# A change to a kernel

A Trainium2 kernel in raw Bass. Each change is traced through the code before it is run; then its result is given, and at the end why.

## The inputs

From the reference program:

~~~python
D_MODEL = 1024
BATCH = 1
SEQ = 512
DEPTH = 1
FOX_HEADS = 4
FOX_HEAD_DIM = D_MODEL // 16
RET_HEADS = 4
RET_HEAD_DIM = D_MODEL // 16
GDN_HEADS = 4
GDN_HEAD_DIM = D_MODEL // 8
FOX_WIDTH = FOX_HEADS * FOX_HEAD_DIM
RET_WIDTH = RET_HEADS * RET_HEAD_DIM
GDN_WIDTH = GDN_HEADS * GDN_HEAD_DIM
D_MIX = FOX_WIDTH + RET_WIDTH + GDN_WIDTH
Q_BLOCK = 128
RET_CHUNK = 128
GDN_CHUNK = 64
CONV_WIDTH = 4
RET_ANGLE_BASE = 10000.0
N_GROUPS = 4
EXPERTS_PER_GROUP = 8
TOP_K_EXPERTS = 2
EXPERT_FF = D_MODEL // 4
NORM_EPS = 1e-6
IN_SPLITS = (FOX_WIDTH, FOX_WIDTH, FOX_WIDTH, FOX_HEADS,
             RET_WIDTH, RET_WIDTH, RET_WIDTH, RET_WIDTH,
             GDN_WIDTH, GDN_WIDTH, GDN_WIDTH, GDN_WIDTH, GDN_HEADS, GDN_HEADS)
D_IN = sum(IN_SPLITS)
kernel_name = "hybrid_fox_retnet_gdn_hmoe"
F32 = jnp.float32
~~~

The reference program's inputs, by name, type and shape:

~~~text
x: float32 [1, 512, 1024]
norm1_w: float32 [1, 1024]
w_in: float32 [1, 1024, 3852]
fox_forget_bias: float32 [1, 4]
gdn_conv_w: float32 [1, 4, 1536]
gdn_a_log: float32 [1, 4]
gdn_dt_bias: float32 [1, 4]
gdn_norm_w: float32 [1, 128]
w_out: float32 [1, 1024, 1024]
norm2_w: float32 [1, 1024]
router_group_w: float32 [1, 1024, 4]
router_group_b: float32 [1, 4]
router_expert_w: float32 [1, 1024, 32]
router_expert_b: float32 [1, 4, 8]
expert_w1: float32 [1, 4, 8, 1024, 256]
expert_w3: float32 [1, 4, 8, 1024, 256]
expert_w2: float32 [1, 4, 8, 256, 1024]
final_norm_w: float32 [1024]
~~~

## The kernel

This version passes the check below. Parts that the changes do not touch are left out, as marked.

~~~python
from contextlib import ExitStack
import math
import numpy as np
import concourse.bass as bass
from concourse import mybir
F32 = mybir.dt.float32
F32R = mybir.dt.float32r
BF16 = mybir.dt.bfloat16
I32 = mybir.dt.int32
U32 = mybir.dt.uint32
ACT = mybir.ActivationFunctionType
ALU = mybir.AluOpType
AX_X = mybir.AxisListType.X
P = 128
D = 1024
S = 512
T = S // P
KC = D // P
HK = KC // 2
NH = 4
HD = 64
GW = NH * P
EPS = 1e-6
NG = 4
EG = 8
NE = NG * EG
FF = 256
CAP = 64
PAIRS = NE // 2
NEG = -1e30
LEVELS = 6
HB = P // 2
FQ, FK, FV, FFG = 0, 256, 512, 768
RQ, RK, RV, RG = 772, 1028, 1284, 1540
GQ, GK, GV, GZ, GA, GB = 1796, 2308, 2820, 3332, 3844, 3848
WMAX = 260
GROUPS = [("n", "zb", GZ + 260, 260), ("n", "fv", FV, 260),
# ... lines 38 to 41 left out
GIDX = {g[1]: i for i, g in enumerate(GROUPS)}
NIN = len(GROUPS)
NOUT = 4
GR_IN = 2 * NIN
GR = GR_IN + 2 * NOUT
AFTER = {g: [] for g in range(GR_IN)}
for _i in range(NIN):
    AFTER[2 * _i + 1].append(("evac", _i))
AFTER[3].append(("gates",))
AFTER[5].append(("gcum",))
AFTER[6] += [("vt", 0), ("vt", 1)]
AFTER[8] += [("vt", 2), ("vt", 3)]
AFTER[9].append(("sq", 0, 0))
AFTER[11].append(("sq", 0, 1))
AFTER[12].append(("ss", 0))
AFTER[13].append(("sq", 1, 0))
AFTER[15].append(("sq", 1, 1))
AFTER[16] += [("ss", 1), ("kt",)]
AFTER[17] += [("prep", 0), ("prep", 1)]
AFTER[18].append(("xt", 0))
for _i in range(LEVELS):
    AFTER[18 + _i].append(("lv", 0, _i))
AFTER[24] += [("fin", 0), ("prep", 2), ("prep", 3)]
AFTER[25].append(("xt", 1))
for _i in range(LEVELS - 1):
    AFTER[25 + _i].append(("lv", 1, _i))
AFTER[26].append(("silu",))
AFTER[29] += [("lv", 1, LEVELS - 1), ("fin", 1)]
FOX = [(u // T, u % T) for u in range(NH * T)]
KSTEPS = len(FOX) + 2
WS = {3 * n: n for n in range(1, T)}
OO = {3 * n + 1: n for n in range(T)}
RS = {2: (0, 0), 3: (0, 2), 8: (2, 0), 9: (2, 2)}
RO = {4: 0, 5: 1, 10: 2, 11: 3}
MT = [0, 1, 4, 5, 6, 7, 2, 3]
PW = [S - j * P for j in range(T)]
POFF = [sum(PW[:j]) for j in range(T)]
def tensor_orders():
    a, b = [("par",)] + [("xT", t, i) for t in range(T) for i in range(2)], []
    for g in range(GR_IN):
        if g % 2 == 0:
            kind = GROUPS[g // 2][0]
            a += [("y", g // 2, n) for n in range(T if kind == "n" else 2)]
        for task in AFTER[g]:
            if task[0] == "vt":
                b.append(task)
            elif task[0] == "gcum":
                b.append(task)
            elif task[0] == "ss":
                b.append(task)
            elif task[0] == "kt":
                b += [("kt", h) for h in range(NH)]
            elif task[0] == "prep":
                b += [(n, task[1]) for n in ("bB", "KK", "QK")]
            elif task[0] == "xt":
                b += [("XT", 2 * task[1]), ("XT", 2 * task[1] + 1)]
            elif task[0] == "lv":
                _, pr, lv = task
                b += [("Y", 2 * pr, lv), ("Y", 2 * pr + 1, lv)]
                if lv:
                    b += [("UT", 2 * pr, lv), ("UT", 2 * pr + 1, lv)]
                b += [("Xp" if lv < LEVELS - 1 else "Up", 2 * pr + i, lv) for i in range(2)]
            elif task[0] == "fin":
                for t in (2 * task[1], 2 * task[1] + 1):
                    b += [("wT", t), ("u0", t)]
    b += [("rT", i) for i in range(4)]
    for k in range(KSTEPS):
        if k < 16:
            a.append(("fS", k))
        if 1 <= k <= 16:
            a.append(("fT", k - 1))
        if k >= 2:
            a.append(("fO", k - 2))
        if k in WS:
            b.append(("wS", WS[k]))
        if k in OO:
            b.append(("o", OO[k]))
            if OO[k] < T - 1:
                b.append(("Sp", OO[k]))
        if k in RS:
            n, j0 = RS[k]
# ... lines 123 to 130 left out
ORDER_A, ORDER_B = tensor_orders()
BANK = {}
# ... lines 133 to 143 left out
CONST = {}
# ... lines 145 to 150 left out
NCONST = _at
NSTAY = CONST["tri"][0]
def constant_table():
    c = np.zeros((P, NCONST), np.float32)
    def put(name, v):
        a, n = CONST[name]
        c[:, a:a + n] = np.asarray(v, np.float32).reshape(P, n)
    r = np.arange(P)
    row, col = r[:, None], r[None, :]
    put("tri", row <= col)
    put("rankm", row < col)
    put("ident", row == col)
    put("strict", row < col)
    put("ones", np.ones((P, P)))
    bits = np.concatenate([np.where(col > row, NEG, 0.0), row == col], 1).astype(np.float32).view(np.uint32) >> 16
    put("negmask", bits.astype(np.uint16).view(np.float32))
    blk = row // HB * HB + np.arange(HB)[None, :]
    put("nM1", -((row % 2 == 0) & (blk == row + 1)).astype(np.float32))
    put("id64", row == blk)
    lv = []
    for n in range(LEVELS - 1):
        b = 2 << n
        lv.append(-((row // (2 * b) == blk // (2 * b)) & (row % (2 * b) >= b) & (blk % (2 * b) < b)).astype(np.float32))
    put("nM", np.stack(lv, 1))
    dm = []
    for h in range(NH):
        rel = np.arange(S)[None, :] - row
        dm.append(np.where(rel >= 0, np.exp(np.maximum(rel, 0) * math.log1p(-(2.0 ** (-5 - h)))), 0.0) * HD ** -0.5)
    put("dm", np.stack(dm, 1))
    lin = (np.arange(HD // 2, dtype=np.float32) / np.float32(HD // 2 - 1)).astype(np.float32)
    inv = (np.float32(1.0) / np.power(np.float32(10000.0), lin).astype(np.float32)).astype(np.float32)
    pos = (np.arange(T)[None, :] * P + row).astype(np.float32)
    ang = (pos[:, :, None] * inv[None, None, :]).astype(np.float32).astype(np.float64)
    put("cos", np.cos(ang))
    put("sin", np.sin(ang))
    put("iota", np.tile(np.arange(CAP), (P, 1)))
    put("tok1", pos + 1)
    put("thr", np.tile(np.arange(8) * CAP, (P, 1)))
    put("desc", np.tile(NE - np.arange(NE), (P, 1)))
    put("gdesc", np.tile(NG - np.arange(NG), (P, 1)))
    put("eps", np.full((P, 1), EPS))
    put("eps128", np.full((P, 1), EPS * P))
    return c
def build(nc, consts, x, n1w, w_in, foxb, convw, alog, dtb, gnw, w_out, n2w, rgw, rgb, rew, reb,
          ew1, ew3, ew2, fnw, out):
    KB = 1024
    BASE = 16512
# ... lines 198 to 200 left out
    RM = R2 + 29 * KB
    R7 = RM + 16 * KB
    R8 = R7 + 12 * KB
    R9 = R8 + 12 * KB
    R5 = R9 + 20 * KB
    R4 = R5 + 8 * KB
    R3 = R4 + 20 * KB
    with ExitStack() as ctx:
        def at(name, shape, offset, dt=F32):
            return nc.alloc_sbuf_tensor_at(name, shape, dt, offset=BASE + offset)
        def sem(name):
            return ctx.enter_context(nc.semaphore(name))
        arena = ctx.enter_context(nc.sbuf_tensor("arena", [P, (229344 - BASE) // 4 - 16], F32))
        CT = at("CT", [P, NCONST], C0)
        def const(name, *dims):
            a, n = CONST[name]
            v = CT[:, a:a + n]
            return v if not dims else v.rearrange(dims[0], **dims[1])
        tri, ident, strict = const("tri"), const("ident"), const("strict")
        maskb = const("negmask").bitcast(BF16)
        ones, eps = const("ones"), const("eps")
# ... lines 222 to 228 left out
        PDT = at("PDT", [P, 4], q0 + 32)
        PAL = at("PAL", [P, 4], q0 + 64)
        PFB = at("PFB", [P, 4], q0 + 96)
        PRB = at("PRB", [P, NG + NE], q0 + 128)
        PCW = at("PCW", [P, 4, 12], q0 + 288)
        PGN = at("PGN", [P, P], q0 + 480)
# ... lines 235 to 242 left out
        X0 = at("X0", [P, T, D], RM)
        mix = at("mix", [P, T, D], RM)
        rq = at("rq", [P, T, 256], R7)
        rk = at("rk", [P, T, 256], R7 + 4 * KB)
# ... lines 247 to 250 left out
        fkT = at("fkT", [P, 2, S], R8 + 4 * KB)
        fv = at("fv", [P, T, 256], R8 + 8 * KB)
        cB8 = at("cB8", [P, NH, S], R9)
        n1b = at("n1b", [P, D], R9 + 12 * KB)
        PW48 = at("PW48", [4 * 12, P], R9)
        rqs = at("rqs", [P, 16], q0 - 64)
        junk = at("junk", [P, D], R9 + 8 * KB)
        cacc = [at(f"cacc{i}", [P, S], R9 + (8 + 2 * i) * KB) for i in range(2)]
        vS = [at(f"vS{i}", [P, S], R9 + (12 + 2 * i) * KB) for i in range(2)]
        nrm = [at(f"nrm{i}", [P, S], R4 + 2 * i * KB) for i in range(4)]
        rtmp = [at(f"rtmp{i}", [P, T, NH, 32], R9 + (8 + 2 * i) * KB) for i in range(4)]
        Sx = [at(f"Sx{i}", [P, S], R9 + (8 + 2 * i) * KB) for i in range(2)]
        Pf = [at(f"Pf{i}", [P, S], R9 + (12 + 2 * i) * KB) for i in range(2)]
        PT = [at(f"PT{i}", [P, T, P], R9 + (16 + 2 * i) * KB) for i in range(2)]
        small = at("small", [P, 1024], R9 + 16 * KB)
        attnT = at("attnT", [P, T, NH, P], R5)
        def pair(name, slot):
            return [at(f"{name}{i}", [P, NH, P], R4 + (slot * 2 + i) * 2 * KB) for i in range(2)]
        Nm, Xm, Um, Ym, Dm = (pair(n, i) for i, n in enumerate(("Nm", "Xm", "Um", "Ym", "Dm")))
        two = lambda a: a.rearrange("p (a b) n -> p a b n", a=2)
        gB = [two(Ym[0]), two(Ym[1])] + [mix[:, 2 * i:2 * i + 2, 0:256].rearrange("p a (b n) -> p a b n", b=2) for i in range(2)]
        def compact(a, n):
            return a.rearrange("p h n -> p (h n)")[:, n * NH * HB:(n + 1) * NH * HB].rearrange("p (h n) -> p h n", h=NH)
        Xc, Uc, Yc = [compact(a, 0) for a in Xm], [compact(a, 1) for a in Xm], [compact(a, 0) for a in Ym]
        UP, DN = slice(0, HB), slice(HB, P)
        rqT = at("rqT", [P, 2, S], R4)
        rkT = at("rkT", [P, 2, S], R4 + 4 * KB)
        retP = [at("retP0", [P, sum(PW)], R4 + 8 * KB), at("retP1", [P, sum(PW)], R1)]
        St = at("St", [P, NH, P], R4 + 18 * KB)
        qT = at("qT", [P, NH, S], R3)
        kT = at("kT", [P, NH, S], R3 + 8 * KB)
        vb = at("vb", [P, T, NH, P], R3 + 16 * KB)
        kbg = at("kbg", [P, T, NH, P], R3 + 24 * KB)
# ... lines 284 to 292 left out
        def sml(a, n):
            return small[:, a:a + n]
        GAB = sml(0, 32).rearrange("p (t n) -> p t n", t=T)
        FFT = sml(32, 16).rearrange("p (t n) -> p t n", t=T)
# ... lines 297 to 303 left out
        ssk, ssq, rks, br, bgr, etr = (sml(512 + 16 * i, 16) for i in range(6))
        pb = [ctx.enter_context(nc.psum_tensor(f"bank{i}", [P, 512], F32)) for i in range(8)]
# ... lines 306 to 317 left out
        sq_done = sem("sq_done"); root_done = sem("root_done"); ss_read = sem("ss_read"); kt_done = sem("kt_done")
# ... lines 319 to 327 left out
        def psum(name):
            return pb[BANK[name][0]]
        def vb4(name, r=slice(0, P)):
            return psum(name)[r, 0:NH * HB].rearrange("p (h n) -> p h n", h=NH)
        def wait_full(e, name):
            b, n = BANK[name]
            e.wait_ge(full[b], n + 1)
        def wait_read(e, name):
            b, n = BANK[name]
            e.wait_ge(free[b], n + 1)
        def release(ins, name):
            return ins.then_inc(free[BANK[name][0]], 1)
        tcol = {"v0": 8, "v1": 10, "k0": 4, "k1": 6, "q0": 0, "q1": 2}
        CONVN = {"v0": 0, "v1": 2, "k0": 4, "k1": 6, "q0": 8, "q1": 10}
# ... lines 342 to 371 left out
        TG = at("TG", [P, T, PAIRS, 4], R3 + 38 * KB)
# ... lines 373 to 392 left out
        cbd = nc.dram_tensor("cbd", [2, NH * T, P], F32, kind="Internal")
        h2d = nc.dram_tensor("h2d", [S, D], F32, kind="Internal")
        yd = nc.dram_tensor("yd", [2 * S, D], F32, kind="Internal")
# ... lines 396 to 414 left out
        LAST = [(0, 1), (2, 3), (4, 7), (5, 6)]
        acc_done = sem("acc_done")
        ssf_done = sem("ssf_done"); fin_done = sem("fin_done")
        def third(p, u):
            return p * (6 if u % 3 == 0 else 5) + u // 3
# ... lines 420 to 432 left out
        def col(a, q):
            return a[:, bass.ds(q, 1)] if not isinstance(q, int) else a[:, q:q + 1]
        block = ctx.enter_context(nc.Block())
        @block.sync
        def _(sp):
# ... lines 438 to 443 left out
            def granule(g):
                if g >= 3:
                    sp.wait_ge(wlo_done, g - 2)
                if g < GR_IN:
                    _, _, c0, w = GROUPS[g // 2]
                    src = w_in[0]
                else:
                    c0, w = 256 * ((g - GR_IN) // 2), 256
                    src = w_out[0]
                k0 = (g % 2) * HK * P
                sp.dma_start(raw[g % 3][:, :, 0:w],
                             src[k0:k0 + HK * P, c0:c0 + w].rearrange("(c p) n -> p c n", p=P)
                             ).then_inc(raw_full[g % 3], 16)
            for g in range(3):
                granule(g)
            sp.dma_start(CT[:, NSTAY:], consts[:, NSTAY:]).then_inc(s_const2, 16)
            for dst, src in ((PDT[:, :], dtb[0:1, :].broadcast_to([P, 4])),
                             (PAL[:, :], alog[0:1, :].broadcast_to([P, 4])),
                             (PFB[:, :], foxb[0:1, :].broadcast_to([P, 4])),
                             (PRB[:, 0:NG], rgb[0:1, :].broadcast_to([P, NG])),
                             (PRB[:, NG:], reb.rearrange("a g e -> a (g e)").broadcast_to([P, NE])),
                             (PGN[:, :], gnw[0:1, :].broadcast_to([P, P]))):
                sp.dma_start(dst, src).then_inc(s_par, 16)
            def columns_out():
                sp.wait_ge(cum_done, 2)
                sp.dma_start(cbd.ap()[0].rearrange("n p -> p n"), c8,
                             allow_slow_non_contiguous=True).then_inc(s_bw, 16)
                sp.dma_start(cbd.ap()[1].rearrange("n p -> p n"), cum[:, 0:16],
                             allow_slow_non_contiguous=True).then_inc(s_bw, 16)
            def rows_in():
                sp.wait_ge(s_bw, 32)
                sp.dma_start(cB8[:, :, :].rearrange("p h n -> p (h n)"), cbd.ap()[0:1].rearrange("o n p -> o (n p)").broadcast_to([P, NH * S])
                             ).then_inc(s_cB, 16)
                for t in range(T):
                    sp.dma_start(gB[t], cbd.ap()[1:2, NH * t:NH * (t + 1), :].rearrange("o (a b) n -> o a b n", a=2).broadcast_to([P, 2, 2, P])).then_inc(s_gB, 16)
            sp.wait_ge(zero_set, 1)
            for g in range(3, GR_IN + 4):
                granule(g)
                if g == 11:
                    columns_out()
                if g == 12:
# ... lines 485 to 494 left out
            def load_w1(u):
                sp.dma_start(w1[u % 4][:, :, :], w1v[u]).then_inc(w1_full[u % 4], 16)
            def load_w3(u):
                sp.dma_start(w3[u % 3][:, :, :], w3v[u]).then_inc(w3_full[u % 3], 16)
            def load_w2(u):
                sp.dma_start(w2[u % 3][:, :, :], w2v[u]).then_inc(w2_full[u % 3], 16)
# ... lines 501 to 529 left out
            with sp.Fori(0, n) as p:
                for u in range(PAIRS - 3):
                    U = p * PAIRS + u
# ... lines 533 to 560 left out
        def _(pe):
            order = {0: list(ORDER_A), 1: list(ORDER_B)}
            def begin(name):
                b, n = BANK[name]
                assert order[b // 4].pop(0) == name, name
                if n:
                    pe.wait_ge(free[b], n)
                return pb[b]
            def end(ins, name):
                ins.then_inc(full[BANK[name][0]], 1)
            def granule(g):
# ... lines 572 to 599 left out
                if half == 0:
                    m.then_inc(half_used, 1)
            def four(name, f):
                ps = begin(name)
                for h in range(NH):
                    o = ps[:, h * P:(h + 1) * P]
                    m = f(h, o)
                end(m, name)
            def blocks(name, f, parts=(UP, DN)):
                ps = begin(name)
                for h in range(NH):
                    for r in parts:
                        m = f(h, r, ps[r, h * HB:(h + 1) * HB])
                end(m, name)
            def mm(o, l, r):
                return pe.matmul(o, l, r, start=True, stop=True)
            def task(k):
                if k[0] == "vt":
                    h = k[1]
                    pe.wait_ge(silu_done, h + 1)
                    four(k, lambda t, o: pe.transpose(o, vS[h % 2][:, t * P:(t + 1) * P], ident))
                elif k[0] == "gcum":
                    pe.wait_ge(gates_done, 1)
                    ps = begin(k)
                    mm(ps[:, 0:16], tri, gg)
                    mm(ps[:, 16:32], ones, gg)
                    pe.matmul(ps[:, 32:48], tri, lf, start=True, stop=False)
                    end(pe.matmul(ps[:, 32:48], ones, lfc, start=False, stop=True), k)
                elif k[0] == "ss":
                    ps = begin(k)
                    for h in range(NH):
                        pe.wait_ge(sq_done, NH * k[1] + h + 1)
                        for t in range(T):
                            m = mm(ps[:, 4 * t + h:4 * t + h + 1], nrm[h][:, t * P:(t + 1) * P], ones[:, 0:1])
                    end(m, k)
                elif k[0] == "kt":
                    for h in range(NH):
                        four(("kt", h), lambda t, o: pe.transpose(o, kT[:, h, t * P:(t + 1) * P], ident))
                elif k[0] == "prep":
                    t = k[1]
                    tk = slice(t * P, (t + 1) * P)
                    pe.wait_ge(rk_done, 1)
                    four(("bB", t), lambda h, o: mm(o, br[:, 4 * t + h:4 * t + h + 1].broadcast_to([P, P]), ident))
                    four(("KK", t), lambda h, o: mm(o, kT[:, h, tk], kT[:, h, tk]))
                    four(("QK", t), lambda h, o: mm(o, kT[:, h, tk], qT[:, h, tk]))
                elif k[0] == "xt":
                    for t in (2 * k[1], 2 * k[1] + 1):
                        pe.wait_ge(uinit, t + 1)
                        blocks(("XT", t), lambda h, r, o: mm(o, Uc[t % 2][r, h, :], id64[r, :]))
                elif k[0] == "lv":
                    _, pr, lv = k
                    for i in range(2):
                        t = 2 * pr + i
                        wait_read(pe, ("Xp", t, lv - 1) if lv else ("XT", t))
                        if lv < LEVELS - 1:
                            blocks(("Y", t, lv), lambda h, r, o: mm(o, Nm[i][r, h, r], Xc[i][r, h, :]))
                        else:
                            blocks(("Y", t, lv), lambda h, r, o: mm(o, Nm[i][UP, h, DN], Xc[i][UP, h, :]), (DN,))
                    if lv:
                        for i in range(2):
                            blocks(("UT", 2 * pr + i, lv), lambda h, r, o: mm(o, Xc[i][r, h, :], id64[r, :]))
                    for i in range(2):
                        t = 2 * pr + i
# ... lines 663 to 770 left out
            def turn_x2(n):
                for c in (2 * n, 2 * n + 1):
                    for t in range(T):
                        wait_read(pe, ("y", NIN + n, t))
                    four(("hT", c), lambda t, o: pe.transpose(o, x2[:, t, c * P:(c + 1) * P], ident))
# ... lines 776 to 825 left out
            def turn(U, s, use):
                pe.wait_ge(gathered[s], use * 16 + 16)
                pe.wait_ge(xt_ready, 2 * U + 2)
                for c in range(KC):
                    m = pe.transpose(pb[1 + c // 4][:, (c % 4) * P:(c % 4 + 1) * P], xg[s][:, c * P:(c + 1) * P], ident)
                m.then_inc(xt_full, 1)
            def start(p):
                indices(p * PAIRS, 0)
                indices(p * PAIRS + 1, 1)
                turn(p * PAIRS, 0, p * 6)
# ... lines 836 to 889 left out
        def weight_high(e, g):
            w = 256 if g >= GR_IN else GROUPS[g // 2][3]
            e.wait_ge(raw_full[g % 3], 16 * (g // 3 + 1))
            if g >= 2:
                n = (g - 2) // 2
                if g % 2 == 0:
                    e.wait_ge(half_used, n + 1)
                else:
                    wait_full(e, ("y", n, (T if n >= NIN or GROUPS[n][0] == "n" else 2) - 1))
            e.activation(whi[g % 2][:, :, 0:w], raw[g % 3][:, :, 0:w], ACT.Copy).then_inc(whi_done, 1)
        @block.scalar
        def _(act):
            cnt = [0]
            def link(ins):
                cnt[0] += 1
                ins.then_inc(act_self, 1)
                act.wait_ge(act_self, cnt[0])
# ... lines 907 to 925 left out
            def evac(n):
                kind, what, _, w = GROUPS[n]
                if kind == "n":
                    for t in range(T):
                        name = ("y", n, t)
                        wait_full(act, name)
                        ps = psum(name)
                        cp = lambda dst, src: act.activation(dst, src, ACT.Copy)
                        if what == "fv":
                            cp(fv[:, t, :], ps[:, 0:256])
                            i = cp(FFT[:, t, :], ps[:, 256:260])
                        elif what == "zb":
                            cp(mix[:, t, GW + 260:D], ps[:, 0:252])
                            i = cp(GAB[:, t, :], ps[:, 252:260])
                        elif what == "za":
                            i = cp(mix[:, t, GW:GW + 260], ps[:, 0:260])
                        elif what == "rg":
                            i = cp(mix[:, t, 256:GW], ps[:, 0:256])
                        else:
                            i = cp({"rq": rq, "rk": rk, "rv": rv}[what][:, t, :], ps[:, 0:256])
                        release(i, name)
                    act.wait_ge(free[BANK[name][0]], BANK[name][1] + 1)
                    act.sem_inc(y_copied, 1) if what not in ("zb", "za", "rg") else act.sem_inc(z_in, 1)
                elif what in ("fq", "fk"):
                    for b in range(2):
                        name = ("y", n, b)
                        wait_full(act, name)
                        release(act.activation((fqT if what == "fq" else fkT)[:, b, :], psum(name)[:, :], ACT.Copy), name)
                    act.wait_ge(free[BANK[name][0]], BANK[name][1] + 1)
                    act.sem_inc(y_copied, 1)
                else:
                    for b in range(2):
                        name = ("y", n, b)
                        blk = tcol[what] + b
                        i = CONVN[what] + b
                        wait_full(act, name)
                        if i >= 2:
                            act.wait_ge(silu_done, i - 1)
                        act.activation(cacc[i % 2][:, :], psum(name)[:, :], ACT.Copy,
                                       scale=PCW[:, 3, blk:blk + 1]).then_inc(tap0_done, 1)
                    for b in range(2):
                        i = CONVN[what] + b
                        wait_read(act, ("y", n, b))
                        h = i % 4
                        if what[0] == "v":
                            dst = vS[h % 2][:, :]
                            if h >= 2:
                                act.wait_ge(vb_done, h - 1)
                        else:
                            dst = (kT if what[0] == "k" else qT)[:, h, :]
                        act.activation(dst, cacc[i % 2][:, :], ACT.Silu).then_inc(silu_done, 1)
                        if b == 0:
                            weight_high(act, 2 * n + 4)
            def task(k):
                if k[0] == "evac":
                    evac(k[1])
                elif k[0] == "gates":
                    act.wait_ge(gexp_in, 1)
                    act.activation(e8, az, ACT.Exp, scale=-1.0)
                    act.activation(eb.rearrange("p (t n) -> p t n", t=T), GAB[:, :, 4:8], ACT.Exp, scale=-1.0)
                    act.activation(ea, PAL[:, :], ACT.Exp).then_inc(gexp_done, 1)
                elif k[0] == "gcum":
                    act.wait_ge(cum_done, 3)
                    act.activation(egc, cum[:, 0:16], ACT.Exp)
                    act.activation(egl, cum[:, 16:32], ACT.Exp)
                    act.activation(etl, tl, ACT.Exp).then_inc(cexp_done, 1)
                elif k[0] == "ss" and k[1] == 1:
                    act.wait_ge(ss_read, 2)
                    act.activation(rks, ssk, ACT.Sqrt, bias=eps)
                    act.activation(rqs[:, :], ssq, ACT.Sqrt, scale=float(P), bias=const("eps128")).then_inc(root_done, 1)
                elif k[0] == "prep":
                    t = k[1]
                    i = t % 2
                    act.wait_ge(d_raw, t + 1)
                    if t >= 2:
                        wait_read(act, ("Up", t - 2, LEVELS - 1))
                    act.activation(two(Xm[i]), gB[t], ACT.Exp).then_inc(xe_done, 1)
                    act.activation(Dm[i][:, :, :], Dm[i][:, :, :], ACT.Exp).then_inc(d_exp, 1)
                elif k[0] == "xt":
                    for t in (2 * k[1], 2 * k[1] + 1):
                        name = ("XT", t)
                        wait_full(act, name)
                        release(act.activation(Xc[t % 2], vb4(name), ACT.Copy), name)
                elif k[0] == "silu":
                    act.wait_ge(z_in, 3)
                    act.activation(mix[:, :, 256:D], mix[:, :, 256:D], ACT.Silu).then_inc(silu2_done, 1)
                    act.activation(PDT[0:1, 0:1], eps[0:1, :], ACT.Exp)
                elif k[0] == "lv" and k[2]:
                    for i in range(2):
                        name = ("UT", 2 * k[1] + i, k[2])
                        wait_full(act, name)
                        if k[2] < LEVELS - 1:
                            release(act.activation(Uc[i], vb4(name), ACT.Copy), name)
                        else:
                            act.activation(Um[i][UP, :, UP], vb4(name, UP), ACT.Copy)
                            release(act.activation(Um[i][DN, :, DN], vb4(name, DN), ACT.Copy), name)
                elif k[0] == "fin":
                    for t in (2 * k[1], 2 * k[1] + 1):
                        for name, dst, sc in ((("wT", t), kbg, -1.0), (("u0", t), vb, 1.0)):
                            wait_full(act, name)
                            j = act.activation(dst[:, t, :, :], psum(name)[:, :].rearrange("p (h n) -> p h n", h=NH),
                                               ACT.Copy, scale=sc)
                            release(j, name)
# ... lines 1029 to 1079 left out
            def squares_and_columns(n):
                for t in range(T):
                    wait_read(act, ("y", NIN + n, t))
                    link(act.activation(sqj[:, :], x2[:, t, n * 256:(n + 1) * 256], ACT.Square,
                                        accum_out=ssp[:, 4 * t + n:4 * t + n + 1]))
                if n == NOUT - 1:
                    act.sem_inc(ssp_done, 1)
                for c in (2 * n, 2 * n + 1)[:1 if n == NOUT - 1 else 2]:
                    name = ("hT", c)
                    wait_full(act, name)
                    release(act.activation(x2T[:, c, :], psum(name)[:, :], ACT.Copy), name)
# ... lines 1091 to 1103 left out
            def turned(U):
                act.wait_ge(xt_full, U + 2)
                act.wait_ge(up_full, U + 1)
                for c in range(HK):
                    m = act.activation(xT[:, c, :], pb[1][:, c * P:(c + 1) * P], ACT.Copy, scale=n2p[:, c:c + 1])
                m.then_inc(xt_ready, 1)
            def unit(p, u):
                U, s = p * PAIRS + u, u % 3
                act.wait_ge(gate_full, U + 2)
                act.activation(sa[:, :], pb[3][:, 0:FF], ACT.Silu, scale=slot[:, u, 0:1]).then_inc(sa_ready, 1)
                if u == PAIRS - 1:
                    act.wait_ge(selt_full, p + 1)
                    act.activation(selT[:, :], pb[0][:, :], ACT.Copy)
                act.wait_ge(ht_full, U + 2)
                act.activation(hidT[:, :, :], pb[4][:, 0:2 * P].rearrange("p (c n) -> p c n", n=P), ACT.Copy).then_inc(ht_ready, 1)
                if u + 1 < PAIRS:
                    turned(U + 1)
            passes(act, unit, lambda p: turned(p * PAIRS))
            act.activation(PDT[0:1, 0:1], eps[0:1, :], ACT.Sqrt)
            for t in range(T):
                act.wait_ge(acc_done, t + 1)
                act.activation(jk[:, :], yt[t][:, 0, :], ACT.Square, accum_out=ssf[:, t:t + 1]).then_inc(ssf_done, 1)
                act.wait_ge(ssf_done, 2 * t + 1)
                act.activation(ssf[:, t:t + 1], ssf[:, t:t + 1], ACT.Sqrt, scale=1.0 / D, bias=eps).then_inc(ssf_done, 1)
        @block.gpsimd
        def _(pool):
            cnt = [0]
            def link(ins):
                cnt[0] += 1
                ins.then_inc(pool_self, 1)
                pool.wait_ge(pool_self, cnt[0])
            def weight_low(g):
                w = 256 if g >= GR_IN else GROUPS[g // 2][3]
                pool.wait_ge(whi_done, g + 1)
                pool.tensor_tensor(wlo[g % 2][:, :, 0:w], raw[g % 3][:, :, 0:w], whi[g % 2][:, :, 0:w].bitcast(F32),
                                   ALU.subtract).then_inc(wlo_done, 1)
            def bc(m):
                return m.unsqueeze(1).broadcast_to([P, NH, P])
            weight_low(0)
            weight_low(1)
            def task(k):
                if k[0] == "prep":
                    t = k[1]
                    i = t % 2
                    tk = slice(t * P, (t + 1) * P)
                    pool.wait_ge(d_exp, t + 1)
                    pool.wait_ge(xe_done, t + 1)
                    pool.tensor_tensor(Ym[i][:, :, :], Dm[i][:, :, :], bc(strict), ALU.mult).then_inc(ds_ready, 1)
                    pool.tensor_tensor(Dm[i][:, :, :], Dm[i][:, :, :], bc(tri), ALU.mult).then_inc(di_ready, 1)
                    wait_full(pool, ("QK", t))
                    pool.tensor_tensor(qT[:, :, tk], qT[:, :, tk], Xm[i][:, :, :], ALU.mult).then_inc(qg_ready, 1)
                elif k == ("evac", GIDX["rv"]):
                    rotary(rq, 1)
                elif k == ("evac", GIDX["za"]):
                    rotary(rk, 2)
# ... lines 1159 to 1189 left out
            link(pool.tensor_tensor(o4, o4, ssx4.unsqueeze(2).broadcast_to([P, 16, HD]), ALU.mult))
            pool.tensor_tensor(mix[:, :, 256:GW], oret[:, :, :], mix[:, :, 256:GW], ALU.mult).then_inc(mixr_done, 1)
            for g in range(GR_IN, GR - 2):
                weight_low(g + 2)
# ... lines 1194 to 1200 left out
            def gather(U, s):
                pool.wait_ge(idx_ready, U + 2)
                pool.sem_inc(pool_step, 1)
                pool.indirect_dma_start(xg[s][:, :], None, h2d.ap()[:, :],
                                        bass.IndirectOffsetOnAxis(ap=tok_i[s][:, 0:1].bitcast(U32), axis=0),
                                        bounds_check=S - 1, oob_is_err=False).then_inc(gathered[s], 16)
            def scatter(U, s):
                pool.wait_ge(oyA, U + 2)
                pool.wait_ge(oyB, U + 2)
                pool.sem_inc(pool_step, 1)
                pool.indirect_dma_start(yd.ap()[:, :],
                                        bass.IndirectOffsetOnAxis(ap=dst_i[s][:, 0:1].bitcast(U32), axis=0),
                                        oy[s][:, :], None, bounds_check=2 * S - 1, oob_is_err=False).then_inc(scattered[s], 16)
            def unit(p, u):
                U, s = p * PAIRS + u, u % 3
                if u < PAIRS - 1:
                    scatter(U, s)
                if u + 3 < PAIRS:
                    gather(U + 3, s)
            def start(p):
                if not isinstance(p, int):
                    scatter(p * PAIRS - 1, 0)
                for k in range(3):
                    gather(p * PAIRS + k, k)
# ... lines 1225 to 1229 left out
        def _(dve):
            cnt = [0]
            def link(ins):
                cnt[0] += 1
                ins.then_inc(dve_self, 1)
                dve.wait_ge(dve_self, cnt[0])
            def v4(name):
                return psum(name)[:, :].rearrange("p (h n) -> p h n", h=NH)
# ... lines 1238 to 1258 left out
            def evac(n):
                kind, what, _, _ = GROUPS[n]
                if what not in CONVN:
                    return
                for b in range(2):
                    name = ("y", n, b)
                    i = CONVN[what] + b
                    blk = tcol[what] + b
                    dve.wait_ge(tap0_done, i + 1)
                    a = cacc[i % 2]
                    for s in (1, 2, 3):
                        j = dve.scalar_tensor_tensor(out=a[:, s:S], in0=psum(name)[:, 0:S - s],
                                                     scalar=PCW[:, 3 - s, blk:blk + 1], in1=a[:, s:S],
                                                     op0=ALU.mult, op1=ALU.add)
                        if s < 3:
                            link(j)
                    release(j, name)
            def gates():
                dve.wait_ge(y_copied, 1)
                dve.wait_ge(z_in, 1)
                dve.wait_ge(s_par, 16 * 6)
                dtv = PDT[:, :].unsqueeze(1).broadcast_to([P, T, 4])
                fbv = PFB[:, :].unsqueeze(1).broadcast_to([P, T, 4])
                dve.tensor_tensor(z8[:, :, 0:4], GAB[:, :, 0:4], dtv, ALU.add)
                link(dve.tensor_tensor(hv[:, :, 4:8], FFT, fbv, ALU.add))
                link(dve.tensor_scalar(z8[:, :, 4:8], hv[:, :, 4:8], -1.0, None, ALU.mult))
                dve.scalar_tensor_tensor(out=az, in0=z8, scalar=-1.0, in1=z8, op0=ALU.mult, op1=ALU.max).then_inc(gexp_in, 1)
                dve.wait_ge(gexp_done, 1)
                link(dve.tensor_scalar(dd, e8, 2.0, None, ALU.add))
                link(dve.reciprocal(sv, dd))
                link(dve.tensor_tensor(sv, sv, e8, ALU.mult))
                link(dve.tensor_tensor(qv, sv, sv, ALU.mult))
                link(dve.tensor_scalar(hv, qv, 1.0 / 17, None, ALU.mult))
                for c in (15, 13, 11, 9, 7, 5, 3):
                    link(dve.scalar_tensor_tensor(out=hv, in0=hv, scalar=1.0 / c, in1=qv, op0=ALU.add, op1=ALU.mult))
                link(dve.scalar_tensor_tensor(out=hv, in0=hv, scalar=1.0, in1=sv, op0=ALU.add, op1=ALU.mult))
                link(dve.tensor_scalar(sp8, z8, 0.0, None, ALU.max))
                link(dve.scalar_tensor_tensor(out=sp8, in0=hv, scalar=2.0, in1=sp8, op0=ALU.mult, op1=ALU.add))
                link(dve.tensor_scalar(eb, eb, 1.0, None, ALU.add))
                dve.reciprocal(beta, eb)
                t3 = lambda a: a.rearrange("p (t n) -> p t n", t=T)
                link(dve.tensor_tensor(t3(gg), sp8[:, :, 0:4], ea.unsqueeze(1).broadcast_to([P, T, 4]), ALU.mult))
                dve.tensor_scalar(t3(lf), sp8[:, :, 4:8], -1.0, None, ALU.mult)
                link(dve.tensor_scalar(gg, gg, -1.0, None, ALU.mult))
                dve.memset(lfc[:, 0:4], 0.0)
                link(dve.tensor_copy(lfc[:, 4:8], lf[:, 0:4]))
                link(dve.tensor_tensor(lfc[:, 8:12], lfc[:, 4:8], lf[:, 4:8], ALU.add))
                dve.tensor_tensor(lfc[:, 12:16], lfc[:, 8:12], lf[:, 8:12], ALU.add).then_inc(gates_done, 1)
            def task(k):
                if k[0] == "evac":
                    evac(k[1])
                elif k[0] == "sq":
                    for h in (2 * k[2], 2 * k[2] + 1):
                        dve.wait_ge(silu_done, NH * (k[1] + 1) + h + 1)
                        src = (kT if k[1] == 0 else qT)[:, h, :]
                        dve.tensor_tensor(nrm[h][:, :], src, src, ALU.mult).then_inc(sq_done, 1)
                elif k[0] == "gates":
                    gates()
                elif k[0] == "gcum":
                    wait_full(dve, k)
                    dve.tensor_copy(cum, psum(k)[:, 0:48]).then_inc(cum_done, 1)
                    dve.wait_ge(cum_done, 1)
                    dve.tensor_scalar(c8.rearrange("p (h t) -> p t h", h=NH), cum[:, 32:48].rearrange("p (t h) -> p t h", t=T),
                                      -float(HD ** 0.5), None, ALU.mult).then_inc(cum_done, 1)
                    release(dve.tensor_tensor(tl, cum[:, 16:32], cum[:, 0:16], ALU.subtract), k)
# ... lines 1324 to 1326 left out
                    link(dve.tensor_tensor(bgc, beta, egc, ALU.mult))
                elif k[0] == "vt":
                    h = k[1]
                    wait_full(dve, k)
                    dve.wait_ge(gates_done, 1)
                    bv = beta.rearrange("p (t n) -> p t n", t=T)[:, :, h:h + 1].broadcast_to([P, T, P])
                    release(dve.tensor_tensor(vb[:, :, h, :], v4(k), bv, ALU.mult), k)
                    dve.wait_ge(free[BANK[k][0]], BANK[k][1] + 1)
                    dve.sem_inc(vb_done, 1)
                elif k[0] == "ss":
                    wait_full(dve, k)
                    release(dve.tensor_copy(ssk if k[1] == 0 else ssq, psum(k)[:, 0:16]), k)
                    dve.wait_ge(free[BANK[k][0]], BANK[k][1] + 1)
                    dve.sem_inc(ss_read, 1)
                    if k[1]:
                        dve.wait_ge(root_done, 1)
                        link(dve.reciprocal(rks, rks))
                        dve.reciprocal(rqs[:, :], rqs[:, :])
                        dve.tensor_tensor(br, beta, rks, ALU.mult)
                        dve.tensor_tensor(bgr, bgc, rks, ALU.mult)
                        link(dve.tensor_tensor(etr, etl, rks, ALU.mult))
                        dve.sem_inc(rk_done, 1)
                elif k[0] == "kt":
                    dve.wait_ge(s_zero, 16 * 2 * T)
                    for h in range(NH):
                        name = ("kt", h)
                        wait_full(dve, name)
                        f = lambda a: a.rearrange("p (t n) -> p t n", t=T)[:, :, h:h + 1].broadcast_to([P, T, P])
                        dve.tensor_tensor(kbg[:, :, h, :], v4(name), f(bgr), ALU.mult)
                        release(dve.tensor_tensor(ktail[:, :, h, :], v4(name), f(etr), ALU.mult), name)
                        dve.wait_ge(free[BANK[name][0]], BANK[name][1] + 1)
                        dve.sem_inc(kt_done, 1)
                elif k[0] == "prep":
# ... lines 1360 to 1363 left out
                    for h in range(NH):
                        j = dve.tensor_scalar(Dm[i][:, h, :], gB[t][:, h // 2, h % 2, :],
                                              cum[:, 4 * t + h:4 * t + h + 1], 0.0, ALU.subtract, ALU.min)
                    j.then_inc(d_raw, 1)
# ... lines 1368 to 1519 left out
            link(j)
            def top(src, desc, mx_, one, scratch, n):
                b = lambda a: a.unsqueeze(2).broadcast_to([P, T, n])
                link(dve.tensor_reduce(mx_, src, AX_X, ALU.max))
                link(dve.tensor_tensor(scratch, src, b(mx_), ALU.is_equal))
                link(dve.tensor_tensor(scratch, scratch, desc.unsqueeze(1).broadcast_to([P, T, n]), ALU.mult))
                link(dve.tensor_reduce(gmx, scratch, AX_X, ALU.max))
                link(dve.tensor_tensor(one, scratch, b(gmx), ALU.is_equal))
# ... lines 1528 to 1549 left out
            def passes_needed():
                link(dve.tensor_reduce(cmax, psum(("rank",))[:, T * NE:(T + 1) * NE], AX_X, ALU.max))
                link(dve.tensor_scalar(t8, const("thr"), cmax, None, ALU.is_lt))
                link(dve.tensor_reduce(npf, t8, AX_X, ALU.add))
                dve.tensor_copy(npi[:, :], npf).then_inc(route_done, 1)
            def choice_weights():
                dve.wait_ge(rexp_done, 1)
                link(dve.tensor_reduce(gsum, gd, AX_X, ALU.add))
                link(dve.reciprocal(gp, gsum))
                dve.wait_ge(rexp_done, 2)
                link(dve.tensor_scalar(den, e2, 1.0, None, ALU.add))
                link(dve.reciprocal(den, den))
                link(dve.tensor_tensor(gate0, gp, den, ALU.mult))
                link(dve.tensor_tensor(gate1, gate0, e2, ALU.mult))
            def gate_columns():
                h1, h2 = (a.rearrange("p t (a u) -> p t a u", a=2) for a in (oh1, oh2))
                g0, g1 = (g.unsqueeze(2).broadcast_to([P, T, PAIRS]) for g in (gate0, gate1))
                link(dve.tensor_tensor(TG[:, :, :, 3], h1[:, :, 0, :], h1[:, :, 1, :], ALU.add))
                link(dve.tensor_tensor(us, h2[:, :, 0, :], h2[:, :, 1, :], ALU.add))
                link(dve.tensor_tensor(us, us, g1, ALU.mult))
                link(dve.tensor_tensor(TG[:, :, :, 2], TG[:, :, :, 3], g0, ALU.mult))
                link(dve.tensor_tensor(us, us, TG[:, :, :, 2], ALU.add))
                dve.tensor_tensor(TG[:, :, :, 2], us, TG[:, :, :, 1], ALU.mult).then_inc(gw_ready, 1)
            def one_hots(U, q):
                dve.wait_ge(idx_full, U + 1)
                r4 = rank.rearrange("p t (a u) -> p t a u", a=2)
                ev = r4[:, :, :, q:q + 1]
                it = const("iota").unsqueeze(1).broadcast_to([P, 2 * T, CAP]).rearrange("p (t e) n -> p t e n", t=T)
                dve.tensor_tensor(sel[:, :, :, :], it, ev.broadcast_to([P, T, 2, CAP]), ALU.is_equal).then_inc(sel_ready, 1)
            def entries(U, q, s, turned):
                dve.wait_ge(idx_full, U + 2)
                link2(dve.tensor_scalar(emp[:, :], pb[0][:, 0:1], 0.0, 4.0 * 2 * S, ALU.is_equal, ALU.mult), U * 2 + 1)
                w = 3 if q or not isinstance(U, int) else 1
                dve.tensor_copy(slot[:, q, 0:w], pb[0][:, 1:1 + w])
                link2(dve.scalar_tensor_tensor(out=col(dsts, q), in0=pb[0][:, 0:1], scalar=-1.0, in1=emp[:, :],
                                               op0=ALU.add, op1=ALU.add), U * 2 + 2)
                dve.wait_ge(xt_full, turned + 1)
                dve.tensor_scalar(tok_i[s][:, :], col(dsts, q), (S - 1) | (4 * S), None, ALU.bitwise_and).then_inc(idx_ready, 1)
            def turned(U):
                dve.wait_ge(xt_full, U + 2)
                dve.wait_ge(up_full, U + 1)
                dve.tensor_tensor(xT[:, 4:8, :], pb[2][:, :].rearrange("p (c n) -> p c n", n=P),
                                  n2p[:, 4:8].unsqueeze(2).broadcast_to([P, HK, P]), ALU.mult).then_inc(xt_ready, 1)
            def link2(ins, n):
                ins.then_inc(loop_self, 1)
                dve.wait_ge(loop_self, n)
# ... lines 1596 to 1617 left out
            def stop(p):
                dve.tensor_scalar(rank, rank, -float(CAP), None, ALU.add).then_inc(next_rank, 1)
                dve.wait_ge(next_rank, p + 1)
            def start(p):
# ... lines 1622 to 1636 left out
            def finish(t):
                dve.wait_ge(ssf_done, 2 * t + 2)
                dve.reciprocal(rf[:, t:t + 1], ssf[:, t:t + 1]).then_inc(rf_done, 1)
                dve.wait_ge(rf_done, t + 1)
                dve.scalar_tensor_tensor(out=yt[t][:, 1, :], in0=yt[t][:, 0, :], scalar=rf[:, t:t + 1], in1=fnb[:, :],
                                         op0=ALU.mult, op1=ALU.mult).then_inc(fin_done, 1)
# ... lines 1643 to 1656 left out
_INS = ["x", "norm1_w", "w_in", "fox_forget_bias", "gdn_conv_w", "gdn_a_log", "gdn_dt_bias", "gdn_norm_w", "w_out",
        "norm2_w", "router_group_w", "router_group_b", "router_expert_w", "router_expert_b",
        "expert_w1", "expert_w3", "expert_w2", "final_norm_w"]
_OUTS = [((1, S, D), "float32")]
def kernel(**inputs):
# ... lines 1662 to 1668 left out
    args = [nc.dram_tensor("const_dram", table.shape, _mybir.dt.from_np(table.dtype), kind="ExternalInput").ap()]
    for name in _INS:
# ... lines 1671 to 1675 left out
        args.append(nc.dram_tensor(f"in_{name}_dram", a.shape, _mybir.dt.from_np(a.dtype), kind="ExternalInput").ap())
    for i, (shape, dtype) in enumerate(_OUTS):
        dt = _mybir.dt.from_np(_np.dtype(dtype))
        args.append(nc.dram_tensor(f"out_{i}_dram", shape, dt, kind="ExternalOutput").ap())
# ... lines 1680 to 1683 left out
~~~

## The check

Each version is built for the chip and then run in the instruction-level simulator with its race detector on. The run must end, and the outputs must be finite and agree with the reference within bounds. A version can fail by a data race, a semaphore race, a deadlock, NaN or inf, wrong values, a read of memory that it has not written, or a refusal by the build. The simulator fills memory that was never written with NaN and refuses most reads of bytes that still belong to an earlier tile.

## Change 1, to the kernel above

~~~diff
--- before.py
+++ after.py
@@ -51,12 +51,9 @@
 AFTER[5].append(("gcum",))
 AFTER[6] += [("vt", 0), ("vt", 1)]
 AFTER[8] += [("vt", 2), ("vt", 3)]
-AFTER[9].append(("sq", 0, 0))
-AFTER[11].append(("sq", 0, 1))
-AFTER[12].append(("ss", 0))
-AFTER[13].append(("sq", 1, 0))
-AFTER[15].append(("sq", 1, 1))
-AFTER[16] += [("ss", 1), ("kt",)]
+AFTER[14].append(("ss", 0))
+AFTER[15].append(("ssT", 0))
+AFTER[16] += [("ss", 1), ("kt2",), ("ssT", 1), ("kt",)]
 AFTER[17] += [("prep", 0), ("prep", 1)]
 AFTER[18].append(("xt", 0))
 for _i in range(LEVELS):
@@ -87,10 +84,10 @@
                 b.append(task)
             elif task[0] == "gcum":
                 b.append(task)
-            elif task[0] == "ss":
+            elif task[0] in ("ss", "ssT"):
                 b.append(task)
-            elif task[0] == "kt":
-                b += [("kt", h) for h in range(NH)]
+            elif task[0] in ("kt", "kt2"):
+                b += [("kt", h) for h in ((0, 1) if task[0] == "kt2" else (2, 3))]
             elif task[0] == "prep":
                 b += [(n, task[1]) for n in ("bB", "KK", "QK")]
             elif task[0] == "xt":
@@ -183,7 +180,7 @@
     ang = (pos[:, :, None] * inv[None, None, :]).astype(np.float32).astype(np.float64)
     put("cos", np.cos(ang))
     put("sin", np.sin(ang))
-    put("iota", np.tile(np.arange(CAP), (P, 1)))
+    put("iota", np.tile(np.arange(CAP).reshape(4, 16).T.ravel(), (P, 1)))
     put("tok1", pos + 1)
     put("thr", np.tile(np.arange(8) * CAP, (P, 1)))
     put("desc", np.tile(NE - np.arange(NE), (P, 1)))
@@ -257,7 +254,8 @@
         junk = at("junk", [P, D], R9 + 8 * KB)
         cacc = [at(f"cacc{i}", [P, S], R9 + (8 + 2 * i) * KB) for i in range(2)]
         vS = [at(f"vS{i}", [P, S], R9 + (12 + 2 * i) * KB) for i in range(2)]
-        nrm = [at(f"nrm{i}", [P, S], R4 + 2 * i * KB) for i in range(4)]
+        nrm = [at(f"nrm{i}", [P, S], R4 + (2 * i + (4 if i >= 4 else 0)) * KB) for i in range(8)]
+        sst = nrm[0]
         rtmp = [at(f"rtmp{i}", [P, T, NH, 32], R9 + (8 + 2 * i) * KB) for i in range(4)]
         Sx = [at(f"Sx{i}", [P, S], R9 + (8 + 2 * i) * KB) for i in range(2)]
         Pf = [at(f"Pf{i}", [P, S], R9 + (12 + 2 * i) * KB) for i in range(2)]
@@ -268,7 +266,8 @@
             return [at(f"{name}{i}", [P, NH, P], R4 + (slot * 2 + i) * 2 * KB) for i in range(2)]
         Nm, Xm, Um, Ym, Dm = (pair(n, i) for i, n in enumerate(("Nm", "Xm", "Um", "Ym", "Dm")))
         two = lambda a: a.rearrange("p (a b) n -> p a b n", a=2)
-        gB = [two(Ym[0]), two(Ym[1])] + [mix[:, 2 * i:2 * i + 2, 0:256].rearrange("p a (b n) -> p a b n", b=2) for i in range(2)]
+        gb01 = at("gb01", [P, 2, 2, 2, P], R9 + 12 * KB)
+        gB = [gb01[:, 0], gb01[:, 1]] + [mix[:, 2 * i:2 * i + 2, 0:256].rearrange("p a (b n) -> p a b n", b=2) for i in range(2)]
         def compact(a, n):
             return a.rearrange("p h n -> p (h n)")[:, n * NH * HB:(n + 1) * NH * HB].rearrange("p (h n) -> p h n", h=NH)
         Xc, Uc, Yc = [compact(a, 0) for a in Xm], [compact(a, 1) for a in Xm], [compact(a, 0) for a in Ym]
@@ -472,6 +471,8 @@
                              allow_slow_non_contiguous=True).then_inc(s_bw, 16)
             def rows_in():
                 sp.wait_ge(s_bw, 32)
+                for h in range(2, NH):
+                    wait_full(sp, ("vt", h))
                 sp.dma_start(cB8[:, :, :].rearrange("p h n -> p (h n)"), cbd.ap()[0:1].rearrange("o n p -> o (n p)").broadcast_to([P, NH * S])
                              ).then_inc(s_cB, 16)
                 for t in range(T):
@@ -629,11 +630,13 @@
                     ps = begin(k)
                     for h in range(NH):
                         pe.wait_ge(sq_done, NH * k[1] + h + 1)
-                        for t in range(T):
-                            m = mm(ps[:, 4 * t + h:4 * t + h + 1], nrm[h][:, t * P:(t + 1) * P], ones[:, 0:1])
+                        m = mm(ps[32 * h:32 * h + 32, :], ones[:, 0:32], nrm[NH * k[1] + h][:, :])
                     end(m, k)
-                elif k[0] == "kt":
-                    for h in range(NH):
+                elif k[0] == "ssT":
+                    wait_read(pe, ("ss", k[1]))
+                    four(k, lambda t, o: pe.transpose(o, sst[:, t * P:(t + 1) * P], ident))
+                elif k[0] in ("kt", "kt2"):
+                    for h in ((0, 1) if k[0] == "kt2" else (2, 3)):
                         four(("kt", h), lambda t, o: pe.transpose(o, kT[:, h, t * P:(t + 1) * P], ident))
                 elif k[0] == "prep":
                     t = k[1]
@@ -976,6 +979,9 @@
                         act.activation(dst, cacc[i % 2][:, :], ACT.Silu).then_inc(silu_done, 1)
                         if b == 0:
                             weight_high(act, 2 * n + 4)
+                        if what[0] != "v":
+                            act.wait_ge(silu_done, i + 1)
+                            act.activation(nrm[i - 4][:, :], dst, ACT.Square).then_inc(sq_done, 1)
             def task(k):
                 if k[0] == "evac":
                     evac(k[1])
@@ -989,7 +995,7 @@
                     act.activation(egc, cum[:, 0:16], ACT.Exp)
                     act.activation(egl, cum[:, 16:32], ACT.Exp)
                     act.activation(etl, tl, ACT.Exp).then_inc(cexp_done, 1)
-                elif k[0] == "ss" and k[1] == 1:
+                elif k[0] == "ssT" and k[1] == 1:
                     act.wait_ge(ss_read, 2)
                     act.activation(rks, ssk, ACT.Sqrt, bias=eps)
                     act.activation(rqs[:, :], ssq, ACT.Sqrt, scale=float(P), bias=const("eps128")).then_inc(root_done, 1)
@@ -1307,11 +1313,6 @@
             def task(k):
                 if k[0] == "evac":
                     evac(k[1])
-                elif k[0] == "sq":
-                    for h in (2 * k[2], 2 * k[2] + 1):
-                        dve.wait_ge(silu_done, NH * (k[1] + 1) + h + 1)
-                        src = (kT if k[1] == 0 else qT)[:, h, :]
-                        dve.tensor_tensor(nrm[h][:, :], src, src, ALU.mult).then_inc(sq_done, 1)
                 elif k[0] == "gates":
                     gates()
                 elif k[0] == "gcum":
@@ -1335,7 +1336,13 @@
                     dve.sem_inc(vb_done, 1)
                 elif k[0] == "ss":
                     wait_full(dve, k)
-                    release(dve.tensor_copy(ssk if k[1] == 0 else ssq, psum(k)[:, 0:16]), k)
+                    if k[1]:
+                        wait_read(dve, ("ssT", 0))
+                    release(dve.tensor_copy(sst[:, :], psum(k)[:, :]), k)
+                elif k[0] == "ssT":
+                    wait_full(dve, k)
+                    cols = psum(k)[:, :].rearrange("p (t h n) -> p t h n", h=NH, n=32)[:, :, :, 0]
+                    release(dve.tensor_copy((ssk if k[1] == 0 else ssq).rearrange("p (t h) -> p t h", t=T), cols), k)
                     dve.wait_ge(free[BANK[k][0]], BANK[k][1] + 1)
                     dve.sem_inc(ss_read, 1)
                     if k[1]:
~~~

### Trace

1. Hunks in order.
- AFTER: the "sq" tasks go. "ss" 0 moves to 14, "ssT" 0 is at 15, and AFTER[16] becomes ss 1, kt2, ssT 1, kt.
- tensor_orders: "ssT" joins ORDER_B, and the four kt tensors split into 0,1 and 2,3.
- iota: the 64 slot numbers are permuted.
- nrm: eight buffers in R4. sst is nrm[0].
- gB[0], gB[1]: from Ym to gb01 at R9+12 KB.
- rows_in: SP waits for vt 2 and vt 3.
- PE: ss becomes four 32-row outputs, ssT transposes sst, kt is split.
- ACT: Square into nrm with sq_done, and the Sqrt pair moves to ssT 1.
- DVE: sq removed, ss copies a bank to sst, ssT extracts 16 columns.

2. Space of nrm. For i=0..3 the offsets are R4+0, 2, 4, 6 KB; for i=4..7 they are `2 * i + 4`: 12, 14, 16, 18 KB. The last ends at 20 KB, which is R3. Nm is 0-4, Xm 4-8, Um 8-12, Ym 12-16, Dm 16-20 KB. Um is skipped. gB has left Ym, so the DMA near granule 12 no longer meets nrm4 and nrm5.

3. Who writes nrm? ACT runs Silu with silu_done, then `act.wait_ge(silu_done, i + 1)`, then Square. First trip k0, b=0: i=4, h=0, nrm[0], wait 5; four v heads plus this one give 5. Middle trip k1, b=1: i=7, nrm[3], wait 8. Last trip q1, b=1: i=11, nrm[7], wait 12. The same-engine read-after-write is held by that wait. sq_done reaches 4 after k and 8 after q, matching `NH * k[1] + h + 1`. The Square increment follows Silu's completion, so PE reading kT in kt is ordered too.

4. Deadlock around weight_high? In evac of q1 (n=7), b=0 runs `weight_high(act, 18)` before its Square; it needs half_used 9, the first half of granule 16. PE reaches granule 16 after ssT 0, which needs DVE's release of ss 0, which needs sq_done 4 from k1. In k1 (n=5), weight_high(14) needs half_used 7, granule 12. PE reaches ss 0 only after granule 14, so nothing loops. ss 1 stands after granule 16 and needs sq_done 8, which ACT can then deliver. PE's granule body is partly left out.

5. SP's new wait: vt 3 is after granule 8 and needs silu_done 4 from v1 (n=3), whose weight_high(10) needs raw granule 10 and granule 8's first half. SP issued granules through 12 before rows_in as the printed `if g == 12` suggests. No cycle.

6. Does gb01 collide? [P,2,2,2,P] is 1024 fp32, 4096 bytes: R9+12 to R9+16 KB, exactly vS0 and vS1. vS0's last user is vt 2, vS1's is vt 3; full is incremented by the final transpose, and the Trainium skill says matmuls complete in program order. The DMA therefore follows every vS read. small starts at 16 KB, cacc ends at 12 KB, cB8 ends at 8 KB.

7. rtmp[2] and rtmp[3] also lie at R9+12 to 16 KB. Can Pool's rotary overwrite gb01 before it is read? Pool's prep 0 and 1 wait d_exp and xe_done. xe_done ends ACT's read of gB, and d_exp follows d_raw, which ends DVE's read. Prep is at AFTER[17]. rotary(rq) is tied to the rv evacuation. Groups 0-1 are zb and fv; the task positions put the conv groups at 2-7. Since rq must already be copied, rv would be at least group 9, granule 19. Pool then runs rotary after prep 1. GROUPS is partly left out and rotary's body too, so this rests on the placement of tasks. gB[2] and gB[3] live in mix, unchanged.

8. ss matmul. `ps[32 * h:32 * h + 32, :]` with ones [128,32] and nrm [128,512]: out [32,512], one bank, start partitions 0, 32, 64, 96. The Trainium skill allows an output start of 0/32/64/96 as a column tile, and first_mm clears only the quadrants written, so four starts do not disturb each other. All 128 partitions are written before the copy.

9. Does the ssT layout match? The transpose gives out[n, 128t + 32h + r] = sum of squares for token 128t+n, head h. `"p (t h n) -> p t h n"` with n index 0 gives [P,4,4]; destination `"p (t h)"` is column 4t+h, as before. Shapes agree.

10. sst lifetime. DVE writes sst (nrm[0]) after full of ss 0, so PE has read nrm[0]. PE's ssT 0 waits the free of ss 0. For ss 1, DVE does `wait_read(dve, ("ssT", 0))`, which follows full of ssT 0, so PE has finished the old bytes. ssT 1 again waits the release. Prep's users of R4 come later: DVE writes Dm after full of ss 1, ACT writes Xm after d_raw, Pool writes Ym after d_exp. Nm's writer is left out; its input KK comes after ssT 1 in PE order.

11. ORDER_B against waits. PE runs ss1, kt0, kt1, ssT1, kt2, kt3, matching tensor_orders. DVE has no "kt2" branch in the printed lines; its "kt" still loops over all four heads after ssT 1. Does PE starve? If four banks rotate, gcum is 4, vt 5, 6, 7, 4, ss0 5, ssT0 6, ss1 7, kt0 4, kt1 5, ssT1 6, kt2 7, kt3 4. ssT1 needs ssT0 freed, already done; kt3 needs kt0 freed, and DVE gets there after ssT1. Bank assignment is partly left out; the later tensors shift by two, and whether any later line depends on that is not visible.

12. ACT's Sqrt waits ss_read 2. DVE increments it in ssT 1 before waiting root_done, so that pair closes. ss_read 1 comes from ssT 0 after the self wait on free, so ssk has landed.

13. iota: reshape(4,16).T.ravel() holds each of 0..63 once. one_hots compares it with rank, and tok, dst and gate columns are taken from the same sel, so slots are merely renumbered. Empty slots are now scattered instead of trailing. 4095 & (511|2048) is 2559, beyond S-1, so those gathers skip their rows as trailing ones did. An expert with few tokens already left low slots empty, so partial filling is not evident.

14. Weighing. No fault follows from the printed lines. The riskiest new access is gb01 over vS and rtmp: `wait_full(sp, ("vt", h))` closes the first side, Pool's `wait_ge(xe_done, t + 1)` and `wait_ge(d_exp, t + 1)` the second. The residue is the hidden group order, the bank shift and the builder's view of output partition 96. The forecast is a pass.

Verdict before the run: it passes the check (chance of passing: 79 in 100).

### Result

The version passed the check. It also gave the right result on a Trainium2 chip.

## Why change 1 passed

A near version read memory that it had not written, or went out of bounds:

~~~text
RuntimeError: Attempt to read data for sbuf tensor Ym0_107 (id: 65) accessed memory that's potentially conflicting with
  - sst_84 (line 210, 
~~~

From that version to this one (the hunks that bear on the fault; 4 others are left out):

~~~diff
--- before.py
+++ after.py
@@ -258,6 +255,6 @@
         cacc = [at(f"cacc{i}", [P, S], R9 + (8 + 2 * i) * KB) for i in range(2)]
         vS = [at(f"vS{i}", [P, S], R9 + (12 + 2 * i) * KB) for i in range(2)]
-        sst = at("sst", [P, S], R4 + 12 * KB)
-        nrm = [at(f"nrm{i}", [P, S], R4 + 2 * i * KB) for i in range(4)]
+        nrm = [at(f"nrm{i}", [P, S], R4 + (2 * i + (4 if i >= 4 else 0)) * KB) for i in range(8)]
+        sst = nrm[0]
         rtmp = [at(f"rtmp{i}", [P, T, NH, 32], R9 + (8 + 2 * i) * KB) for i in range(4)]
         Sx = [at(f"Sx{i}", [P, S], R9 + (8 + 2 * i) * KB) for i in range(2)]
@@ -270,5 +267,6 @@
         Nm, Xm, Um, Ym, Dm = (pair(n, i) for i, n in enumerate(("Nm", "Xm", "Um", "Ym", "Dm")))
         two = lambda a: a.rearrange("p (a b) n -> p a b n", a=2)
-        gB = [two(Ym[0]), two(Ym[1])] + [mix[:, 2 * i:2 * i + 2, 0:256].rearrange("p a (b n) -> p a b n", b=2) for i in range(2)]
+        gb01 = at("gb01", [P, 2, 2, 2, P], R9 + 12 * KB)
+        gB = [gb01[:, 0], gb01[:, 1]] + [mix[:, 2 * i:2 * i + 2, 0:256].rearrange("p a (b n) -> p a b n", b=2) for i in range(2)]
         def compact(a, n):
             return a.rearrange("p h n -> p (h n)")[:, n * NH * HB:(n + 1) * NH * HB].rearrange("p (h n) -> p h n", h=NH)
@@ -474,4 +472,6 @@
             def rows_in():
                 sp.wait_ge(s_bw, 32)
+                for h in range(2, NH):
+                    wait_full(sp, ("vt", h))
                 sp.dma_start(cB8[:, :, :].rearrange("p h n -> p (h n)"), cbd.ap()[0:1].rearrange("o n p -> o (n p)").broadcast_to([P, NH * S])
                              ).then_inc(s_cB, 16)
~~~

The likeliest place to break is R4+12 KB. Ym0 starts there (slot 3: `(slot * 2 + i) * 2 * KB`), and nrm[4] now starts there too (2·4+4 = 12).

In the near version `sst` was placed at `R4 + 12 * KB`, while `gB = [two(Ym[0]), ...` still made Ym0 the target of SP's broadcast DMA near granule 12. DVE's copy for ("ss", 1) comes after granule 16 and before prep 0 reads gB[0], so it overwrites those rows. The message names the pair: a read of Ym0 meets bytes of `sst`. The reader is likely DVE's `tensor_scalar(Dm[i]..., gB[t]...)`; the message does not print the instruction.

The rule, from the message and the code, is that two names over the same bytes need disjoint lifetimes.

Here `gb01 = at("gb01", ..., R9 + 12 * KB)` takes the rows out of R4, and `sst = nrm[0]` sits on Nm0. Ym0 is next written by Pool after `d_exp`, which follows DVE's Dm write, itself behind full of ss 1, when PE has read nrm[4].

The new home covers vS0 and vS1, so `wait_full(sp, ("vt", h))` for h = 2, 3 holds the DMA until PE has read both. In the kernel before the change, the four nrm buffers ended at R4+8 KB, below Ym.

The trace in hindsight. Step 2 decided it: gB has left Ym, so the DMA no longer meets nrm4 and nrm5. Steps 6 and 10 close the new home and the reused R4 bytes.

False: step 13, "already left low slots empty". The old iota was 0..63 in order, so n tokens filled slots 0..n-1 and the high slots stayed empty; slot 0 stayed empty only for zero tokens.

Step 6 leaves out n1b and Pf, which also cover R9+12 to 16 KB.

Step 4 rested on PE's partly hidden granule body, step 7 on a guessed place for the rv group, and step 11 on an assumed bank rotation. The pass settles these for this run, and the chip gave the right result too; the output start at partition 96 was accepted.

To carry over. When a scratch buffer is placed by offset, list every other name over those bytes, aliases such as gB over Ym included, and check that no write of the scratch falls between a DMA prefetch into them and the last read of what it brought. When the prefetch target moves instead, check that its DMA waits for the last reader of the new bytes.
